# A change to a kernel

A Trainium2 kernel in raw Bass. Each change is traced through the code before it is run; then its result is given, and at the end why.

## The inputs

From the reference program:

~~~python
D_MODEL = 1024
BATCH = 1
SEQ = 512
DEPTH = 2
N_MEM = 256
N_MIXERS = 2
N_GLA = (DEPTH + 1) // 2
N_CONV = DEPTH // 2
GLA_HEADS = 4
GLA_DK = 128
GLA_DV = 256
GLA_QK = GLA_HEADS * GLA_DK
GLA_V = GLA_HEADS * GLA_DV
GLA_GATE_RANK = 16
GLA_GATE_NORM = 16.0
GLA_CHUNK = 64
CONV_CH = D_MODEL
CONV_WIDTH = 31
MEM_HEADS = 4
MEM_DH = 128
MEM_W = MEM_HEADS * MEM_DH
D_FF = 2816
ALPHA = (2 * DEPTH) ** 0.25
BETA = (8 * DEPTH) ** -0.25
LN_EPS = 1e-5
RMS_EPS = 1e-6
GLA_IN = 2 * GLA_QK + 2 * GLA_V + GLA_GATE_RANK + MEM_W
GLA_OUT_IN = GLA_V + MEM_W
CONV_IN = 2 * CONV_CH + MEM_W
CONV_OUT_IN = CONV_CH + MEM_W
kernel_name = "hybrid_gla_conformer_deepnorm_memory"
_drawn_inputs = setup_inputs
def setup_inputs(seed: int = 0) -> dict:
    key = jax.random.key(seed)
    ks = jax.random.split(key, 20)
    nrm = lambda k, shape, s: jax.random.normal(k, shape, jnp.float32) * s
    return {
        "x": nrm(ks[0], (BATCH, SEQ, D_MODEL), 1.0),
        "mem": nrm(ks[1], (BATCH, N_MEM, D_MODEL), 1.0),
        "ln_g": 1.0 + nrm(ks[2], (DEPTH, 3, D_MODEL), 0.01),
        "ln_b": nrm(ks[3], (DEPTH, 3, D_MODEL), 0.01),
        "ffn1_w_gu": nrm(ks[4], (DEPTH, D_MODEL, 2 * D_FF), D_MODEL ** -0.5),
        "ffn1_w_down": nrm(ks[5], (DEPTH, D_FF, D_MODEL), BETA * D_FF ** -0.5),
        "ffn2_w_gu": nrm(ks[6], (DEPTH, D_MODEL, 2 * D_FF), D_MODEL ** -0.5),
        "ffn2_w_down": nrm(ks[7], (DEPTH, D_FF, D_MODEL), BETA * D_FF ** -0.5),
        "mem_w_kv": nrm(ks[8], (DEPTH, D_MODEL, 2 * MEM_W), D_MODEL ** -0.5),
        "gla_w_in": nrm(ks[9], (N_GLA, D_MODEL, GLA_IN), D_MODEL ** -0.5),
        "gla_w_gate2": nrm(ks[10], (N_GLA, GLA_GATE_RANK, GLA_QK), GLA_GATE_RANK ** -0.5),
        "gla_b_gate": nrm(ks[11], (N_GLA, GLA_QK), 0.01),
        "gla_g_onorm": 1.0 + nrm(ks[12], (N_GLA, GLA_DV), 0.01),
        "gla_w_out": nrm(ks[13], (N_GLA, GLA_OUT_IN, D_MODEL), BETA * GLA_OUT_IN ** -0.5),
        "conv_w_in": nrm(ks[14], (N_CONV, D_MODEL, CONV_IN), D_MODEL ** -0.5),
        "conv_w_dw": nrm(ks[15], (N_CONV, CONV_WIDTH, CONV_CH), CONV_WIDTH ** -0.5),
        "conv_b_dw": nrm(ks[16], (N_CONV, CONV_CH), 0.01),
        "conv_ln_g": 1.0 + nrm(ks[17], (N_CONV, CONV_CH), 0.01),
        "conv_ln_b": nrm(ks[18], (N_CONV, CONV_CH), 0.01),
        "conv_w_out": nrm(ks[19], (N_CONV, CONV_OUT_IN, D_MODEL), BETA * CONV_OUT_IN ** -0.5),
    }
def setup_inputs(seed=0):
    import zlib
    import numpy as np
    out = dict(_drawn_inputs(seed))
    spreads = {}
    factors = {'gla_w_gate2': 3.108,
     'gla_b_gate': 24.252,
     'gla_g_onorm': 55.629,
     'conv_b_dw': 8.0,
     'conv_ln_g': 53.668,
     'conv_ln_b': 54.165,
     'mem': 3.328,
     'mem_w_kv': 3.24}
    for name, (base, spread) in spreads.items():
        noise = np.random.default_rng([zlib.crc32(name.encode()), seed]).standard_normal(out[name].shape)
        drawn = base * np.exp(spread * noise) if base else spread * noise
        out[name] = __import__('jax').numpy.asarray(drawn.astype(out[name].dtype))
    for name, factor in factors.items():
        out[name] = (out[name] * factor).astype(out[name].dtype)
    return out
~~~

## The kernel

This version passes the check below. Parts that the changes do not touch are left out, as marked.

~~~python
from contextlib import ExitStack
import concourse.bass as bass
from concourse import mybir
ALU = mybir.AluOpType
ACT = mybir.ActivationFunctionType
F32 = mybir.dt.float32
F32R = mybir.dt.float32r
I32 = mybir.dt.int32
AX_X = mybir.AxisListType.X
P = 128
SEQ = 512
D = 1024
DK = D // P
# ... lines 14 to 16 left out
FF = 2816
FK = FF // P
# ... lines 19 to 23 left out
WIDTH = 31
# ... lines 25 to 41 left out
N_FFN = FK + 16
FFN_N = [8, 70, 108, 168]
GLA_N, GLA_OUT_N = 46, 62
CONV_N, CONV_OUT_N = 146, 160
DIAG_N = CONV_N + 10
# ... lines 47 to 53 stand in the diff
LN_ROW = {0: 0, 1: 1, 2: 2, 3: 3, 5: 4, 6: 5}
HALVED = [6, 6, 6, 6, DK, 6, 6]
UNIT = [0, 2, 4, 6, 8, 9, 11]
# ... lines 57 to 68 left out
def x_base(ln, h=1):
    return DK * (UNIT[ln] + h + 1)
# ... lines 71 to 73 left out
    return range(TB) if HALVED[ln] == DK else range(2 * h, 2 * h + 2)
RES_BASE = [0, 8, 24, 32, 40, 40, 56]
RES_PER = {0: 1, 1: 2, 2: 1, 3: 1, 5: 2, 6: 1}
# ... lines 77 to 82 stand in the diff
        def views(*specs):
            got = []
            with ExitStack() as part:
                for n, (name, shape, dt) in enumerate(specs):
                    got.append(part.enter_context(nc.sbuf_tensor(name, shape, dt)))
            return got
        def sb(name, shape, dt=F32):
            return ctx.enter_context(nc.sbuf_tensor(name, shape, dt))
        w_tap_hi = sb("w_tap_hi", [P, 2 * WIDTH], F32R)
        w_tap_lo = sb("w_tap_lo", [P, 2 * WIDTH], F32R)
        tiny = sb("tiny", [P, 72])
        prm = sb("prm", [P, ROWS])
        w_dw = sb("w_dw", [P, DK * WIDTH])
# ... lines 96 to 101 left out
        xlo = sb("xlo", [P, DK, SEQ], F32R)
        u = sb("u", [P, DK, SEQ])
        raw = sb("raw", [P, 2, 8, 256])
# ... lines 105 to 110 stand in the diff
        act_out = [scratch[:, 7, :], scratch[:, 8, :]]
        diag_rstd = rstd
        mean_sq, sq_mean, var, rs = tiny[:, 0:8], tiny[:, 8:12], tiny[:, 12:16], tiny[:, 16:20]
        rms_v, rms_r, minus_half = tiny[:, 20:36], tiny[:, 36:52], tiny[:, 52:68]
        row_max, neg_max, row_sum, inv_sum = (small[:, 4 * i:4 * i + 4] for i in range(4))
        xin, mem_in, mem_hi, mem_lo, kv_t, kv_v, rows_in, dw_in = views(
            ("xin", [P, TB, D], F32), ("mem_in", [P, MB, D], F32),
            ("mem_hi", [P, DK, NMEM], F32R), ("mem_lo", [P, DK, NMEM], F32R),
            ("kv_t", [P, DEPTH, 8, NMEM], F32), ("kv_v", [P, DEPTH, MB, 512], F32),
            ("rows_in", [ROWS, P], F32), ("dw_in", [WIDTH, D], F32))
# ... lines 121 to 152 left out
        rows_loaded, mem_loaded, x_loaded, consts, gate_w_loaded = (
            sem(n) for n in ("rows_loaded", "mem_loaded", "x_loaded", "consts", "gate_w_loaded"))
        raw_loaded = [sem("raw_loaded0"), sem("raw_loaded1")]
        hi_ready, lo_ready, w_used = sem("hi_ready"), sem("lo_ready"), sem("w_used")
        tr_done, tr_evac = sem("tr_done"), sem("tr_evac")
        mem_hi_ready, mem_ready = sem("mem_hi_ready"), sem("mem_ready")
        kv_evac, kvv_done, kvv_evac, kv_stored, kv_loaded = (
            sem(n) for n in ("kv_evac", "kvv_done", "kvv_evac", "kv_stored", "kv_loaded"))
        silu_done, mul_done, h_hi_done, h_done = (
            sem(n) for n in ("silu_done", "mul_done", "h_hi_done", "h_done"))
        y_even, y_evac, res_done, u0_ready, u_acc, q_acc, sq_done = (
            sem(n) for n in ("y_even", "y_evac", "res_done", "u0_ready", "u_acc", "q_acc", "sq_done"))
        shift_mm, shift_ready, stats_mm, stat_step, var_ready, rs_ready, rstd_diag, mean_mm, rstd_mm = (
            sem(n) for n in ("shift_mm", "shift_ready", "stats_mm", "stat_step", "var_ready",
                             "rs_ready", "rstd_diag", "mean_mm", "rstd_mm"))
        y_half, u_half, sq_half, q_half = (sem(n) for n in ("y_half", "u_half", "sq_half", "q_half"))
        centred, normed, affine_done, x_hi_ready, x_ready = (
            sem(n) for n in ("centred", "normed", "affine_done", "x_hi_ready", "x_ready"))
        gla_evac, z_mm, gate_act, gate_chain, vt_mm, v_evac, exps, prods = (
            sem(n) for n in ("gla_evac", "z_mm", "gate_act", "gate_chain", "vt_mm", "v_evac",
                             "exps", "prods"))
        scores_mm, max_done, neg_max_done, p_exp, inv_done, p_norm, pt_mm, pt_evac, mo_mm, mo_hi_done, mo_done = (
            sem(n) for n in ("scores_mm", "max_done", "neg_max_done", "p_exp", "inv_done", "p_norm",
                             "pt_mm", "pt_evac", "mo_mm", "mo_hi_done", "mo_done"))
        kdt_mm, kdt_evac, att_mm, att_evac, ds_mm, state_done, o_mm, o_read, ss_done = (
            sem(n) for n in ("kdt_mm", "kdt_evac", "att_mm", "att_evac", "ds_mm", "state_done",
                             "o_mm", "o_read", "ss_done"))
        reset_done, att_clear = sem("reset_done"), sem("att_clear")
        rms_mm, rms_var, rms_rs, rms_diag, rms_bcast, y_scaled, y_ready, y_hi_done, y_done, gla_masks = (
            sem(n) for n in ("rms_mm", "rms_var", "rms_rs", "rms_diag", "rms_bcast", "y_scaled",
# ... lines 183 to 188 stand in the diff
        fin_mm, fin_act, fin_dve, out_stored = (sem(n) for n in ("fin_mm", "fin_act", "fin_dve", "out_stored"))
        block = ctx.enter_context(nc.Block())
        @block.sync
# ... lines 192 to 198 stand in the diff
            def ffn(f):
                layer, which = divmod(f, 2)
                w_gu = a["ffn1_w_gu" if which == 0 else "ffn2_w_gu"][layer].rearrange("(k p) n -> p k n", p=P)
                w_dn = a["ffn1_w_down" if which == 0 else "ffn2_w_down"][layer].rearrange("(k p) n -> p k n", p=P)
                n0 = FFN_N[f]
                if f == 0:
                    for i in range(FK // 2):
                        load(n0 + 2 * i, 0, cols(w_gu, i * 256))
                        load(n0 + 2 * i + 1, 1, cols(w_gu, i * 256 + FF))
                        if i < 2 * len(TAPS_K):
# ... lines 209 to 217 stand in the diff
                    for c, kc in enumerate(DOWN_K):
                        load(n0 + 4 * p + c, c % 2, cols(w_dn[:, k:k + kc, :], p * 256))
                        k += kc
            def diagonals(g):
                kc = TAPS_K[g]
                sp.wait_ge(w_used, DIAG_N + g - 1)
                for half, to in enumerate((whi, wlo)):
                    sp.dma_start(to[:, g % 2, 0:kc, :].bitcast(F32), diag_dram[g, half, :, 0:kc, :]).then_inc(diag_loaded[g % 2], 16)
            def out_proj(w, n0, free=None):
                w = w.rearrange("(k p) n -> p k n", p=P)
                wa, wb = w[:, B_K:B_K + A_K, :], w[:, 0:B_K, :]
                load(n0, 0, cols(wa, 0), free)
                load(n0 + 1, 1, cols(wa, 256), free)
                if free is not None:
# ... lines 232 to 239 left out
            def load_parameters():
                r0 = 0
                for name, rows in (("ln_g", DEPTH * 3 * DK), ("ln_b", DEPTH * 3 * DK), ("conv_b_dw", DK),
# ... lines 243 to 246 left out
                    sp.dma_start(rows_in[r0:r0 + rows, :], src).then_inc(rows_loaded, 16)
                    r0 += rows
                sp.dma_start(dw_in[:, :], a["conv_w_dw"][0]).then_inc(rows_loaded, 16)
            sp.dma_start(mem_in[:, :, :], a["mem"][0].rearrange("(b p) d -> p b d", p=P)).then_inc(mem_loaded, 16)
            for layer in range(DEPTH):
                w = a["mem_w_kv"][layer].rearrange("(k p) n -> p k n", p=P)
                for c in range(4):
                    n = KV_N + 4 * layer + c
                    load(n, n % 2, cols(w, c * 256))
                    if n == 1:
                        sp.dma_start(xin[:, :, :], a["x"][0].rearrange("(b p) d -> p b d", p=P)).then_inc(x_loaded, 16)
# ... lines 258 to 263 left out
            load(n + 2, 0, cols(w, 3344, P))
            load(n + 3, 1, cols(w, 3472, P))
            sp.wait_ge(x_ready, x_base(LN_FFN[0]) + DK)
            sp.wait_ge(kv_stored, 64)
            sp.dma_start(kv_of[0], kv_dram[0]).then_inc(kv_loaded, 16)
            with sp.Fori(0, 6) as i:
                load(n + 4 + 2 * i, 0, cols(w, i * 512))
                load(n + 5 + 2 * i, 1, cols(w, i * 512 + 256))
            out_proj(a["gla_w_out"][0], GLA_OUT_N)
            ffn(1)
# ... lines 274 to 290 stand in the diff
            out_proj(a["conv_w_out"][0], CONV_OUT_N, free=DIAG_N)
            ffn(3)
            to = out[0].rearrange("(b p) d -> p b d", p=P)
            for k in range(DK):
                sp.wait_ge(fin_act, k + 1)
                sp.dma_start(to[:, 0:2, k * P:(k + 1) * P], out_tok[:, k, 0:2, :]).then_inc(out_stored, 16)
            for k in range(DK):
                if k < 4:
                    sp.wait_ge(fin_dve, k + 1)
                else:
                    sp.wait_ge(fin_act, DK + k - 3)
                sp.dma_start(to[:, 2:4, k * P:(k + 1) * P], out_tok[:, k, 2:4, :]).then_inc(out_stored, 16)
            sp.wait_ge(out_stored, 16 * 2 * DK)
        @block.gpsimd
        def _(pool):
            def split_lo(n, s, kc=8, width=256, after_dve=False):
                pool.wait_ge(hi_ready, n + 1)
                if after_dve:
                    pool.wait_ge(lo_ready, n)
                nc.gpsimd.tensor_tensor(wlo[:, s, 0:kc, 0:width], raw[:, s, 0:kc, 0:width],
                                        whi[:, s, 0:kc, 0:width].bitcast(F32), ALU.subtract).then_inc(lo_ready, 1)
            def lo_of(base, ks, tok, lo, hi):
                for k in ks:
# ... lines 314 to 316 left out
                    nc.gpsimd.tensor_tensor(lo[:, k, tok], u[:, k, tok], hi[:, k, tok].bitcast(F32),
                                            ALU.subtract).then_inc(x_ready, 1)
# ... lines 319 to 322 left out
            def norm(ln):
# ... lines 324 to 326 left out
                lo_of(x_base(ln, 1), range(DK), tokens(ln, 1), xlo, xhi)
# ... lines 328 to 333 left out
            for k in range(DK):
                pool.wait_ge(mem_hi_ready, 2 * k + 2)
                nc.gpsimd.tensor_tensor(mem_lo[:, k, :], kv_t[:, 0, k, :],
# ... lines 337 to 343 stand in the diff
                g, kc = i // 2, TAPS_K[i // 2]
                if i:
                    pool.wait_ge(diag_stored, 16 * i)
                values = (w_tap_lo if i % 2 else w_tap_hi)[:, :].bitcast(F32).rearrange("p (t j) -> p j t", t=2)
# ... lines 348 to 387 left out
        def _(act):
            def split_hi(turn, s, kc=8, width=256, late=False, used=None):
                n = 2 * turn + s
                if isinstance(n, int) and n >= N_CHUNKS:
                    return
                if not isinstance(n, int) or n >= 2:
                    act.wait_ge(w_used, n - 1 if used is None else used)
                loads = turn + 1 if not isinstance(turn, int) or n < DIAG_N else turn - 1
                if late:
                    loads = turn - 1
                act.wait_ge(raw_loaded[s], 16 * loads)
                nc.scalar.copy(whi[:, s, 0:kc, 0:width], raw[:, s, 0:kc, 0:width]).then_inc(hi_ready, 1)
            def ffn_pair(f, i, nxt):
                t0 = FFN_N[f] // 2
                act.wait_ge(w_used, FFN_N[f] + 2 * i + 1)
                split_hi(t0 + i + 1, 0, 8 if nxt else DOWN_K[0], late=f == 3)
                for t in range(2):
                    if not isinstance(i, int) or f + i > 0:
                        act.wait_ge(h_done, FK * f + 2 * i)
                    nc.scalar.activation(act_out[t], bank[t][:, :], ACT.Silu).then_inc(silu_done, 1)
                act.wait_ge(w_used, FFN_N[f] + 2 * i + 2)
                split_hi(t0 + i + 1, 1, 8 if nxt else DOWN_K[1], late=f == 3)
                if isinstance(i, int) and f + i == 0:
                    act.wait_ge(kv_stored, 64)
# ... lines 412 to 417 stand in the diff
                    if d == 0:
                        act.wait_ge(u0_ready, ln + 1)
                    else:
                        act.wait_ge(y_evac, Y_BASE[ln] + d + 1)
                    if d >= 2:
                        act.wait_ge(q_acc, ACC_BASE[ln] + max(1, d - 2))
                    nc.scalar.activation(sq[t], u[:, d, :], ACT.Square).then_inc(sq_done, 1)
            def half_squares(ln, h, ds):
                tok = tokens(ln, h)
                for d in ds:
# ... lines 428 to 436 left out
            def spare_split_hi(f):
                n = FFN_N[f] + FK + 14
                act.wait_ge(w_used, FFN_N[f] + FK)
                act.wait_ge(raw_loaded[0], 16 * (n // 2 + 1 if f < 3 else n // 2 - 1))
                nc.scalar.copy(spare_hi[:, 0:DOWN_K[2], :], raw[:, 0, 0:DOWN_K[2], :]).then_inc(hi_ready, 1)
# ... lines 442 to 467 left out
            def affine(ln, h, ks, hi, g_row, b_row, func=ACT.Identity):
                tok, done = tokens(ln, h), DK * (UNIT[ln] + h)
                def rounded(k):
                    act.wait_ge(affine_done, done + k + 1)
                    nc.scalar.copy(hi[:, k, tok], u[:, k, tok]).then_inc(x_hi_ready, 1)
# ... lines 473 to 509 left out
            def probs_back(m, h):
# ... lines 511 to 515 left out
                nc.scalar.copy(probs_t[:, 0, :], bank[6][:, :]).then_inc(pt_evac, 1)
                if m == 1:
                    act.wait_ge(pt_mm, 2 * g + 2)
                    nc.scalar.copy(probs_t[:, 1, :], bank[7][:, :]).then_inc(pt_evac, 1)
            def mo_hi_copy(m, h):
                g = HEADS * m + h
                act.wait_ge(mo_mm, g + 1)
                nc.scalar.copy(mo_hi_of[m][:, h, :], bank[7][:, :]).then_inc(mo_hi_done, 1)
            def x_part(k0):
                for k in range(k0, k0 + 4):
                    act.wait_ge(tr_done, 1 + DK + k)
                    nc.scalar.copy(u[:, k, :], bank[4 + k % 4][:, :]).then_inc(tr_evac, 1)
                    act.wait_ge(tr_evac, 1 + k)
                    nc.scalar.copy(xhi[:, k, :], u[:, k, :]).then_inc(x_hi_ready, 1)
            for k in range(DK):
                act.wait_ge(tr_done, 1 + k)
                nc.scalar.copy(kv_t[:, 0, k, :], bank[4 + k % 4][:, 0:NMEM]).then_inc(mem_hi_ready, 1)
                act.wait_ge(mem_hi_ready, 2 * k + 1)
                nc.scalar.copy(mem_hi[:, k, :], kv_t[:, 0, k, :]).then_inc(mem_hi_ready, 1)
                if k % 4 == 3:
                    split_hi(0, k // 4)
            for n in range(8):
                act.wait_ge(w_used, n + 1)
                split_hi(n // 2 + 1, n % 2)
                for t in range(2):
                    if n == 0 and t == 0:
                        act.wait_ge(mem_ready, DK)
                    nc.scalar.copy(kv_t[:, n // 4, 2 * (n % 4) + t, :], bank[2 * (n % 2) + t][:, 0:NMEM]).then_inc(kv_evac, 1)
                if n < 2:
                    x_part(4 * n)
                if n == 2:
                    act.wait_ge(tr_done, 2 * DK + 1)
                    nc.scalar.copy(prm[:, :], bank[4][:, 0:ROWS]).then_inc(tr_evac, 1)
# ... lines 549 to 555 stand in the diff
            act.wait_ge(kvv_evac, 4)
            for layer in range(DEPTH):
                act.dma_start(kv_dram[layer, :, 0:1024],
# ... lines 559 to 564 left out
            def step(j, kc=8, width=256):
                act.wait_ge(w_used, GLA_N + j + 1)
# ... lines 567 to 587 left out
            def to_sbuf(dst, b):
                nc.scalar.copy(dst, bank[b][:, :]).then_inc(gla_evac, 1)
# ... lines 590 to 593 left out
            nc.scalar.copy(a_t, bank[2][0:RANK, :]).then_inc(gla_evac, 1)
# ... lines 595 to 602 left out
            for j in range(8):
                if j < 6:
                    step(4 + j)
                else:
                    act.wait_ge(w_used, GLA_N + 4 + j + 1)
# ... lines 608 to 626 left out
            def kd_evac(h):
                act.wait_ge(kdt_mm, h + 1)
                nc.scalar.copy(bk[:, h, :], bank[4][:, :]).then_inc(kdt_evac, 1)
            kd_evac(0)
            for h in range(HEADS):
                if h + 1 < HEADS:
                    kd_evac(h + 1)
                for e, tmp in ((0, exp_a), (1, exp_b)):
                    b = bank[2 * (h % 2) + e][:, :]
                    act.wait_ge(o_mm, 2 * h + e + 1)
                    nc.scalar.copy(u[:, 2 * h + e, :], b).then_inc(o_read, 1)
# ... lines 638 to 640 left out
            for j in range(4):
# ... lines 642 to 644 left out
                for k in (range(0, 4) if j == 2 else range(4, 8) if j == 3 else ()):
# ... lines 646 to 648 left out
                    nc.scalar.copy(y_hi[:, k, :], u[:, k, :]).then_inc(y_hi_done, 1)
# ... lines 650 to 653 left out
            def conv_step(j, kc=8):
                act.wait_ge(w_used, CONV_N + j + 1)
                split_hi(t0 + (j + 2) // 2, j % 2, kc)
            def a_copies(i):
                for t in range(2):
                    nc.scalar.copy(conv_in[:, 2 * i + t, PAD:PAD + SEQ], bank[t][:, :]).then_inc(conv_evac, 1)
            def sigmoids(i):
                if i:
                    act.wait_ge(glu_done, 2 * i)
                for t in range(2):
                    nc.scalar.activation(act_out[t], bank[2 + t][:, :], ACT.Sigmoid).then_inc(conv_evac, 1)
# ... lines 665 to 682 stand in the diff
                act.wait_ge(glu_done, 4 + t + 1)
# ... lines 684 to 712 stand in the diff
            ffn(3)
            ln = LN_FFN[3]
            def last_affine(h, *ks):
                affine(ln, h, ks, None, ROW_G + LN_ROW[ln] * DK, ROW_B + LN_ROW[ln] * DK)
            def to_tokens(h, ks):
                for k in ks:
                    act.wait_ge(fin_mm, DK * h + k + 1)
                    nc.scalar.copy(out_tok[:, k, 2 * h:2 * h + 2, :],
# ... lines 721 to 729 left out
        def _(dve):
            def split_lo(n, s, kc=8, width=256):
                dve.wait_ge(hi_ready, n + 1)
                if not isinstance(n, int) or n:
                    dve.wait_ge(lo_ready, n)
                nc.vector.tensor_tensor(wlo[:, s, 0:kc, 0:width], raw[:, s, 0:kc, 0:width],
                                        whi[:, s, 0:kc, 0:width].bitcast(F32), ALU.subtract).then_inc(lo_ready, 1)
            def ffn_pair(f, i, nxt=True):
                split_lo(FFN_N[f] + 2 * i + 2, 0, 8 if nxt else DOWN_K[0])
                for t in range(2):
                    dve.wait_ge(w_used, FFN_N[f] + 2 * i + 2)
                    dve.wait_ge(silu_done, FK * f + 2 * i + t + 1)
                    nc.vector.tensor_tensor(act_out[t], act_out[t], bank[2 + t][:, :], ALU.mult).then_inc(mul_done, 1)
                split_lo(FFN_N[f] + 2 * i + 3, 1, 8 if nxt else DOWN_K[1])
                for t in range(2):
                    dve.wait_ge(h_hi_done, FK * f + 2 * i + t + 1)
# ... lines 746 to 751 stand in the diff
                dve.wait_ge(y_evac, Y_BASE[ln] + d + 1)
                if isinstance(d, int) and d == 1:
# ... lines 754 to 758 left out
            def add_square(ln, d, t):
                dve.wait_ge(sq_done, Y_BASE[ln] + d + 1)
                if isinstance(d, int) and d == 1:
# ... lines 762 to 765 left out
            def take_shift(ln):
                dve.wait_ge(y_evac, Y_BASE[ln] + 1)
                dve.wait_ge(shift_ready, ln + 1)
                nc.vector.tensor_tensor(u[:, 0, :], u[:, 0, :], shift, ALU.subtract).then_inc(u0_ready, 1)
            def scaled_x(ln, d):
# ... lines 771 to 774 left out
                else:
                    nc.vector.scalar_tensor_tensor(out=u[:, d, :], in0=src[:, d, :], scalar=ALPHA, in1=shift,
                                                   op0=ALU.mult, op1=ALU.subtract).then_inc(res_done, 1)
# ... lines 778 to 781 left out
            def residual_pair(ln, p, n_used, coef, banks):
                for t in range(2):
# ... lines 784 to 790 left out
                    else:
                        dve.wait_ge(w_used, n_used)
# ... lines 793 to 799 left out
            def half_block(ln, h, d, n_used, coef, banks):
                tok, no = tokens(ln, h), half_no(ln, h, d)
                dve.wait_ge(res_done, RES_BASE[ln] + RES_PER[ln] * (d + 1))
                if h == 1 and d == 7:
                    dve.wait_ge(w_used, n_used)
# ... lines 805 to 822 left out
            def norm_by_halves(ln, n_used, coef, banks, n, width=256):
# ... lines 824 to 836 left out
                if n is not None:
                    split_lo(n + 1, 1, 8, width)
                norm(ln, 1)
            def spare_split_lo(n):
                dve.wait_ge(hi_ready, n + 1)
                dve.wait_ge(lo_ready, n)
                nc.vector.tensor_tensor(spare_lo[:, 0:DOWN_K[2], :], raw[:, 0, 0:DOWN_K[2], :],
                                        spare_hi[:, 0:DOWN_K[2], :].bitcast(F32), ALU.subtract).then_inc(lo_ready, 1)
# ... lines 845 to 850 stand in the diff
                    else:
                        split_lo(n0 + 4 * p + 2, 0, DOWN_K[2])
                    split_lo(n0 + 4 * p + 3, 1, DOWN_K[3])
                    if p < 3:
                        split_lo(n0 + 4 * p + 4, 0, DOWN_K[0])
                        residual_pair(ln, p, n0 + 4 * p + 4, 0.5, DOWN_BANKS[p])
                        split_lo(n0 + 4 * p + 5, 1, DOWN_K[1])
# ... lines 858 to 870 left out
            def norm(ln, h):
# ... lines 872 to 880 left out
                nc.vector.tensor_tensor(var[:, part], mean_sq[:, c0 + nb:c0 + 2 * nb], sq_mean[:, part],
                                        ALU.subtract).then_inc(stat_step, 1)
# ... lines 883 to 906 left out
            def maxima(m, h):
                g = HEADS * m + h
                for j in range(2):
                    dve.wait_ge(scores_mm, 2 * g + j + 1)
                    nc.vector.tensor_reduce(row_max[:, 2 * j:2 * j + 2],
                                            bank[4 + j][:, :].rearrange("p (b m) -> p b m", b=2),
                                            AX_X, ALU.max).then_inc(max_done, 1)
                dve.wait_ge(max_done, 2 * g + 2)
                nc.vector.tensor_scalar(neg_max, row_max, -MEM_SCALE, None, ALU.mult).then_inc(neg_max_done, 1)
            def normalise(m, h):
                g = HEADS * m + h
                probs = pp_of[m][:, 0:1024].rearrange("p (b m) -> p b m", b=TB)
                dve.wait_ge(p_exp, 4 * g + 4)
                nc.vector.reciprocal(inv_sum, row_sum).then_inc(inv_done, 1)
                dve.wait_ge(inv_done, g + 1)
                for b in range(TB):
                    nc.vector.tensor_scalar(probs[:, b, :], probs[:, b, :], inv_sum[:, b:b + 1], None,
                                            ALU.mult).then_inc(p_norm, 1)
# ... lines 925 to 931 left out
            def mo_lo_part(m, h):
                dve.wait_ge(mo_hi_done, HEADS * m + h + 1)
                nc.vector.tensor_tensor(mo_lo_of[m][:, h, :], bank[7][:, :], mo_hi_of[m][:, h, :].bitcast(F32),
                                        ALU.subtract).then_inc(mo_done, 1)
# ... lines 936 to 938 left out
            dve.wait_ge(x_ready, x_base(LN_FFN[0]) + DK)
# ... lines 940 to 942 left out
            def gate(h):
# ... lines 944 to 947 left out
                nc.vector.tensor_tensor(gate_t, gate_t, exp_a, ALU.subtract).then_inc(gate_chain, 1)
                dve.wait_ge(gate_chain, 3 * h + 3)
                nc.vector.tensor_tensor_scan(bk[:, h, :], reset, gate_t, 0.0, ALU.mult, ALU.add).then_inc(gate_chain, 1)
            def decayed(h):
# ... lines 952 to 957 left out
                nc.vector.tensor_tensor(gate_t.rearrange("p (c s) -> p c s", s=CHUNK),
                                        b_h[:, :, CHUNK - 1:CHUNK].to_broadcast([P, NCH, CHUNK]), b_h,
                                        ALU.subtract).then_inc(prods, 1)
# ... lines 961 to 1020 left out
            for h in range(HEADS):
# ... lines 1022 to 1030 left out
                for k in (2 * h, 2 * h + 1):
                    dve.wait_ge(y_hi_done, k + 1)
                    nc.vector.tensor_tensor(y_lo[:, k, :], u[:, k, :], y_hi[:, k, :].bitcast(F32),
# ... lines 1034 to 1039 stand in the diff
                dve.wait_ge(conv_evac, c_evac)
                for t in range(2):
                    nc.vector.tensor_tensor(conv_in[:, 2 * i + t, PAD:PAD + SEQ], conv_in[:, 2 * i + t, PAD:PAD + SEQ],
                                            act_out[t], ALU.mult).then_inc(glu_done, 1)
            def cin_lo_parts():
                for t in range(2):
                    dve.wait_ge(cin_hi_done, t + 1)
# ... lines 1047 to 1058 stand in the diff
                            nc.vector.tensor_scalar(u[:, c, :], src, w, prm[:, ROW_BDW + c:ROW_BDW + c + 1],
                                                    ALU.mult, ALU.add).then_inc(taps_done, 1)
                        else:
                            dve.wait_ge(taps_done, 2 * WIDTH * i + 2 * (j - 1) + t + 1)
                            nc.vector.scalar_tensor_tensor(out=u[:, c, :], in0=src, scalar=w, in1=u[:, c, :],
                                                           op0=ALU.mult, op1=ALU.add).then_inc(taps_done, 1)
                    for step, *which in between.get(j, ()):
                        step(*which)
            def take_out_shift(i):
                for t in range(2):
                    d = 2 * i + t
                    if d == 0:
                        take_shift(LN_CONV)
# ... lines 1072 to 1108 stand in the diff
            residual_out(LN_CONV_OUT, CONV_OUT_N)
            ffn(3)
            for k in range(4):
# ... lines 1112 to 1115 left out
        def _(pe):
            def mm3(to, s, k, t, hi, lo, start, stop):
                w = slice(t * P, t * P + P)
                nc.tensor.matmul(to, whi[:, s, k, w], hi, start=start, stop=False)
                nc.tensor.matmul(to, whi[:, s, k, w], lo, start=False, stop=False)
                return nc.tensor.matmul(to, wlo[:, s, k, w], hi, start=False, stop=stop)
            def mm3_half(h, to, w_hi, w_lo, k, t, hi, lo, k_in, start, stop):
                w, tok = slice(t * P, t * P + P), slice(HALF * h, HALF * h + HALF)
                nc.tensor.matmul(to[:, tok], w_hi[:, k, w], hi[:, k_in, tok], start=start, stop=False, skip_group_check=True)
# ... lines 1125 to 1132 stand in the diff
                    for k in range(DK):
                        for t, b in enumerate(banks):
                            last = mm3(bank[b][:, :], s, k, t, xhi[:, k, :], xlo[:, k, :], k == 0, k == DK - 1)
                last.then_inc(w_used, 1)
            def by_halves(s, banks, hi, lo, ready, start):
                for k in range(DK + 1):
                    if k < DK:
                        pe.wait_ge(x_hi_ready, ready + k + 1)
                        for t, b in enumerate(banks):
                            for half in (whi, wlo):
                                nc.tensor.matmul(bank[b][:, :], half[:, s, k, t * P:t * P + P], hi[:, k, 0:SEQ],
                                                 start=(start and k == 0 and half is whi), stop=False)
                    if k:
                        pe.wait_ge(x_ready, ready + k)
# ... lines 1147 to 1176 left out
            def fed_half(ln, h, s, banks):
                tok, base = tokens(ln, h), x_base(ln, h)
                for k in range(DK + 1):
# ... lines 1180 to 1185 left out
                    if k:
                        pe.wait_ge(x_ready, base + k)
# ... lines 1188 to 1193 left out
            def first_chunks(ln, n, banks0, banks1):
                for h in range(2):
                    pe.wait_ge(lo_ready, n + 1)
                    last = fed_half(ln, h, 0, banks0)
                    if h:
                        last.then_inc(w_used, 1)
                    else:
                        pe.wait_ge(lo_ready, n + 2)
# ... lines 1202 to 1207 left out
                    if h:
                        last.then_inc(w_used, 1)
            def ffn_pair(f, i, between=None):
                n = FFN_N[f] + 2 * i
                if not isinstance(i, int):
                    pe.wait_ge(silu_done, FK * f + 2 * i)
# ... lines 1214 to 1219 left out
                if not isinstance(i, int):
                    pe.wait_ge(mul_done, FK * f + 2 * i)
                chunk(n + 1, 1, (2, 3))
            def down_pair(f, p):
                ln, n = LN_FFN[f], FFN_N[f] + FK + 4 * p
                k0 = 0
                for c, kc in enumerate(DOWN_K):
                    pe.wait_ge(lo_ready, n + c + 1)
                    if p == 0:
                        pe.wait_ge(h_done, FK * f + k0 + kc)
# ... lines 1230 to 1482 left out
            for h in range(HEADS):
# ... lines 1484 to 1489 left out
                for e in range(2):
                    to = bank[2 * (h % 2) + e]
                    if h >= 2:
                        pe.wait_ge(o_read, 4 * (h - 2) + 2 * e + 2)
                    cols = slice(h * 256 + e * P, h * 256 + (e + 1) * P)
# ... lines 1495 to 1532 left out
            def diag_chunk(g):
                pe.wait_ge(diag_loaded[g % 2], 32 * (g // 2 + 1))
                if g == 0:
                    pe.wait_ge(cin_done, 2)
                    pe.wait_ge(conv_evac, 20)
                for j in range(TAPS_K[g]):
                    tap = 8 * g + j
                    for t in range(2):
                        last = mm3(bank[2 + t][:, :], g % 2, j, t, cin_hi[:, t, tap:tap + SEQ], cin_lo[:, t, tap:tap + SEQ],
                                   tap == 0, tap == WIDTH - 1)
                last.then_inc(w_used, 1)
# ... lines 1544 to 1550 stand in the diff
            pe.wait_ge(conv_evac, 9)
            scores(1, 0)
            pe.wait_ge(conv_evac, 10)
            conv_chunk(6)
            transposes(1, 0)
            pe.wait_ge(conv_evac, 12)
# ... lines 1557 to 1563 left out
            pe.wait_ge(conv_evac, 18)
# ... lines 1565 to 1575 left out
            pe.wait_ge(shift_ready, LN_CONV + 1)
            out_a(LN_CONV_OUT, CONV_OUT_N, 0, 1, mo_hi_c, mo_lo_c)
            pe.wait_ge(conv_evac, 22)
# ... lines 1579 to 1625 left out
~~~

## The check

Each version is built for the chip and then run in the instruction-level simulator with its race detector on. The run must end, and the outputs must be finite and agree with the reference within bounds. A version can fail by a data race, a semaphore race, a deadlock, NaN or inf, wrong values, a read of memory that it has not written, or a refusal by the build. The simulator fills memory that was never written with NaN and refuses most reads of bytes that still belong to an earlier tile.

## Change 1, to the kernel above

~~~diff
--- before.py
+++ after.py
@@ -47,7 +47,9 @@
 N_CHUNKS = 206
 DOWN_K = [4, 4, 7, 7]
 A_K, B_K = 4, 8
-PE_C = 6
+PE_C = 4
+EARLY = 10
+CONV_COLS = [0, D, 256, D + 256, 2 * D, 2 * D + 256, 512, 512 + D, 768, 768 + D]
 TAPS_K = [8, 8, 8, 7]
 LN_FFN = [0, 2, 3, 6]
 LN_GLA_OUT, LN_CONV, LN_CONV_OUT = 1, 4, 5
@@ -77,6 +79,7 @@
 def build(nc, a, out):
     kv_dram = nc.dram_tensor("kv_scratch", (DEPTH, P, 2048), F32, kind="Internal").ap()
     diag_dram = nc.dram_tensor("diag_scratch", (len(TAPS_K), 2, P, 8, 2 * P), F32, kind="Internal").ap()
+    lo_dram = nc.dram_tensor("lo_scratch", (EARLY, 2, P, 4, 256), F32, kind="Internal").ap()
     with ExitStack() as ctx:
         def sem(name):
             return ctx.enter_context(nc.semaphore(name))
@@ -105,6 +108,8 @@
         whi = sb("whi", [P, 2, 8, 256], F32R)
         wlo = sb("wlo", [P, 2, 8, 256], F32R)
         diag_tmp, = views(("diag_tmp", [P, 8, 2 * P], F32R))
+        early_raw, early_hi, early_lo = views(
+            ("early_raw", [P, 4, 256], F32), ("early_hi", [P, 4, 256], F32R), ("early_lo", [P, 4, 256], F32R))
         scratch = sb("scratch", [P, 9, SEQ])
         usum, qsum, shift, delta, rstd = (scratch[:, i, :] for i in range(5))
         sq = [scratch[:, 5, :], scratch[:, 6, :]]
@@ -183,6 +188,9 @@
                              "y_ready", "y_hi_done", "y_done", "gla_masks"))
         diag_built, diag_stored = sem("diag_built"), sem("diag_stored")
         diag_loaded = [sem("diag_loaded0"), sem("diag_loaded1")]
+        early_loaded, early_hi_done, early_done, early_stored = (
+            sem(n) for n in ("early_loaded", "early_hi_done", "early_done", "early_stored"))
+        conv_lo_loaded = [sem("conv_lo_loaded0"), sem("conv_lo_loaded1")]
         conv_evac, glu_done, taps_done, conv_pad, tap_split, cin_hi_done, cin_done = (
             sem(n) for n in ("conv_evac", "glu_done", "taps_done", "conv_pad", "tap_split",
                              "cin_hi_done", "cin_done"))
@@ -192,7 +200,10 @@
         def _(sp):
             def load(n, s, src, free=None):
                 if not isinstance(n, int) or n >= 2:
-                    sp.wait_ge(lo_ready, n - 1 if free is None else free)
+                    if free is None:
+                        sp.wait_ge(lo_ready, n - 1)
+                    else:
+                        sp.wait_ge(hi_ready, free)
                 sp.dma_start(raw[:, s, 0:src.shape[1], 0:src.shape[2]], src).then_inc(raw_loaded[s], 16)
             def cols(w, c0, width=256):
                 return w[:, :, bass.ds(c0, width)]
@@ -209,9 +220,30 @@
                             sp.wait_ge(diag_built, i + 1)
                             sp.dma_start(diag_dram[i // 2, i % 2], diag_tmp[:, :, :].bitcast(F32)).then_inc(diag_stored, 16)
                 else:
-                    with sp.Fori(0, FK // 2) as i:
+                    def gate_and_up(i):
                         load(n0 + 2 * i, 0, cols(w_gu, i * 256))
                         load(n0 + 2 * i + 1, 1, cols(w_gu, i * 256 + FF))
+                    def early_load(e):
+                        sp.dma_start(early_raw[:, :, :], cols(w_conv[:, 4 * (f - 1):4 * f, :], e * 256)).then_inc(early_loaded, 16)
+                    def early_store(e):
+                        to = lo_dram[bass.ds(e, 1), f - 1].rearrange("e p k n -> p (e k) n")
+                        sp.dma_start(to, early_lo[:, :, :].bitcast(F32)).then_inc(early_stored, 16)
+                    w_conv = a["conv_w_in"][0].rearrange("(k p) n -> p k n", p=P)
+                    if f < 3:
+                        gate_and_up(0)
+                        gate_and_up(1)
+                        sp.wait_ge(x_ready, x_base((LN_GLA_OUT, LN_FFN[1])[f - 1]) + DK)
+                        early_load(0)
+                        with sp.Fori(2, FK // 2) as i:
+                            gate_and_up(i)
+                            sp.wait_ge(early_done, EARLY * (f - 1) + i)
+                            early_store(i - 2)
+                            early_load(i - 1)
+                        sp.wait_ge(early_done, EARLY * f + 1)
+                        early_store(EARLY - 1)
+                    else:
+                        with sp.Fori(0, FK // 2) as i:
+                            gate_and_up(i)
                 n0 += FK
                 with sp.Fori(0, 4) as p:
                     k = 0
@@ -274,17 +306,17 @@
             ffn(2)
             w = a["conv_w_in"][0].rearrange("(k p) n -> p k n", p=P)
             n = CONV_N
-            with sp.Fori(0, 2) as i:
-                load(n + 2 * i, 0, cols(w, i * 256))
-                load(n + 2 * i + 1, 1, cols(w, i * 256 + D))
-            load(n + 4, 0, cols(w, 2 * D))
-            load(n + 5, 1, cols(w, 2 * D + 256))
+            for j in range(4):
+                load(n + j, j % 2, cols(w, CONV_COLS[j]))
             sp.wait_ge(x_ready, x_base(LN_FFN[2]) + DK)
             sp.dma_start(kv_of[1], kv_dram[1]).then_inc(kv_loaded, 16)
-            load(n + 6, 0, cols(w, 768))
-            load(n + 7, 1, cols(w, 768 + D))
-            load(n + 8, 0, cols(w, 512))
-            load(n + 9, 1, cols(w, 512 + D))
+            sp.wait_ge(early_stored, 16 * (2 * EARLY + 1))
+            for j in range(2, 10):
+                sp.wait_ge(w_used, n + j - 1)
+                sp.dma_start(wlo[:, j % 2, :, :].rearrange("p (e k) n -> p e k n", e=2).bitcast(F32),
+                             lo_dram[CONV_COLS[j] // 256].rearrange("e p k n -> p e k n")).then_inc(conv_lo_loaded[j % 2], 16)
+                if j < 8:
+                    load(n + j + 2, j % 2, cols(w, CONV_COLS[j + 2]), free=n + j + 1)
             sp.wait_ge(diag_stored, 16 * 2 * len(TAPS_K))
             diagonals(0)
             diagonals(1)
@@ -337,7 +369,7 @@
                                         mem_hi[:, k, :].bitcast(F32), ALU.subtract).then_inc(mem_ready, 1)
             lo_of(0, range(DK), slice(0, SEQ), xlo, xhi)
             pool.wait_ge(tap_split, 1)
-            nc.gpsimd.tensor_tensor(w_tap_lo[:, :], w_dw[:, PE_C * WIDTH:DK * WIDTH], w_tap_hi[:, :].bitcast(F32),
+            nc.gpsimd.tensor_tensor(w_tap_lo[:, :], w_dw[:, PE_C * WIDTH:(PE_C + 2) * WIDTH], w_tap_hi[:, :].bitcast(F32),
                                     ALU.subtract).then_inc(tap_split, 1)
             pool.wait_ge(tap_split, 2)
             for i in range(2 * len(TAPS_K)):
@@ -412,6 +444,9 @@
                 for t in range(2):
                     act.wait_ge(mul_done, FK * f + 2 * i + t + 1)
                     nc.scalar.copy(h_hi[:, bass.ds(2 * i + t, 1), :], act_out[t].rearrange("p (a s) -> p a s", a=1)).then_inc(h_hi_done, 1)
+                if f in (1, 2) and not (isinstance(i, int) and i == 0):
+                    act.wait_ge(early_loaded, 16 * (EARLY * (f - 1) + i))
+                    nc.scalar.copy(early_hi[:, :, :], early_raw[:, :, :]).then_inc(early_hi_done, 1)
             def squares(ln, p):
                 for t in range(2):
                     d = 2 * p + t
@@ -549,7 +584,7 @@
                     act.wait_ge(tr_done, 2 * DK + 2)
                     nc.scalar.copy(w_dw[:, :], bank[5][:, 0:DK * WIDTH]).then_inc(tr_evac, 1)
                     act.wait_ge(tr_evac, DK + 2)
-                    nc.scalar.copy(w_tap_hi[:, :], w_dw[:, PE_C * WIDTH:DK * WIDTH]).then_inc(tap_split, 1)
+                    nc.scalar.copy(w_tap_hi[:, :], w_dw[:, PE_C * WIDTH:(PE_C + 2) * WIDTH]).then_inc(tap_split, 1)
             for j in range(4):
                 act.wait_ge(kvv_done, j + 1)
                 nc.scalar.copy(kv_v[:, j // 2, j % 2, :], bank[4 + j][:, :]).then_inc(kvv_evac, 1)
@@ -665,18 +700,20 @@
             for i in range(2):
                 conv_step(2 * i)
                 a_copies(i)
+                act.wait_ge(w_used, CONV_N + 2 * i + 2)
+                sigmoids(i)
                 conv_step(2 * i + 1)
-                sigmoids(i)
             for c in range(2):
                 conv_step(4 + c)
                 for t in range(2):
                     nc.scalar.copy(qm_c[:, 2 * c + t, :], bank[2 * c + t][:, :]).then_inc(conv_evac, 1)
             exps_of(1, 0)
             conv_step(6)
-            a_copies(3)
+            a_copies(2)
             probs_back(1, 0)
+            act.wait_ge(w_used, CONV_N + 8)
+            sigmoids(2)
             conv_step(7)
-            sigmoids(2)
             mo_hi_copy(1, 0)
             exps_of(1, 1)
             for t in range(2):
@@ -684,29 +721,30 @@
                 nc.scalar.copy(cin_hi[:, t, :], conv_in[:, PE_C + t, :]).then_inc(cin_hi_done, 1)
             act.sem_inc(hi_ready, len(TAPS_K))
             act.wait_ge(w_used, DIAG_N - 1)
-            a_copies(2)
+            a_copies(3)
             probs_back(1, 1)
             act.wait_ge(w_used, DIAG_N)
             sigmoids(3)
             shift_copy(LN_CONV, 0)
             mo_hi_copy(1, 1)
             exps_of(1, 2)
+            squares(LN_CONV, 0)
             probs_back(1, 2)
-            squares(LN_CONV, 0)
+            squares(LN_CONV, 1)
             mo_hi_copy(1, 2)
             exps_of(1, 3)
-            squares(LN_CONV, 1)
             split_hi(CONV_OUT_N // 2, 0, A_K)
             probs_back(1, 3)
-            split_hi(CONV_OUT_N // 2, 1, A_K)
+            act.wait_ge(w_used, DIAG_N + len(TAPS_K))
             for t in range(2):
                 c = PE_C + t
                 nc.scalar.activation(u[:, c, :], bank[2 + t][:, :], ACT.Identity,
                                      bias=prm[:, ROW_BDW + c:ROW_BDW + c + 1]).then_inc(conv_evac, 1)
             mo_hi_copy(1, 3)
+            split_hi(CONV_OUT_N // 2, 1, A_K)
             squares(LN_CONV, 2)
+            squares(LN_CONV, 3)
             split_hi(CONV_OUT_N // 2 + 1, 0, B_K)
-            squares(LN_CONV, 3)
             split_hi(CONV_OUT_N // 2 + 1, 1, B_K)
             affine(LN_CONV, 0, range(DK), c_hi, ROW_CG, ROW_CB, ACT.Silu)
             out_proj(LN_CONV_OUT, CONV_OUT_N)
@@ -746,6 +784,11 @@
                     nc.vector.tensor_tensor(h_lo[:, bass.ds(2 * i + t, 1), :], act_out[t].rearrange("p (a s) -> p a s", a=1),
                                             h_hi[:, bass.ds(2 * i + t, 1), :].bitcast(F32),
                                             ALU.subtract).then_inc(h_done, 1)
+                if f in (1, 2) and not (isinstance(i, int) and i == 0):
+                    dve.wait_ge(early_hi_done, EARLY * (f - 1) + i)
+                    dve.wait_ge(early_stored, 16 * (EARLY * (f - 1) + i))
+                    nc.vector.tensor_tensor(early_lo[:, :, :], early_raw[:, :, :], early_hi[:, :, :].bitcast(F32),
+                                            ALU.subtract).then_inc(early_done, 1)
             def blk(x, d):
                 return x[:, bass.ds(d, 1), :].rearrange("p a s -> p (a s)")
             def add_sum(ln, d):
@@ -845,6 +888,8 @@
             def residual_ffn(f, ln, n0):
                 if f == 0:
                     dve.wait_ge(diag_stored, 16 * 2 * len(TAPS_K))
+                elif f < 3:
+                    dve.wait_ge(early_stored, 16 * (EARLY * f + 1))
                 for p in range(4):
                     if p == 3:
                         spare_split_lo(n0 + 14)
@@ -1034,6 +1079,8 @@
                                             ALU.subtract).then_inc(y_done, 1)
             split_lo(GLA_OUT_N + 2, 0)
             residual_out(LN_GLA_OUT, GLA_OUT_N)
+            dve.sem_inc(early_done, 1)
+            dve.sem_inc(early_stored, 16)
             ffn(1)
             ffn(2)
             def glu(i, c_evac):
@@ -1047,12 +1094,12 @@
                     nc.vector.tensor_tensor(cin_lo[:, t, :], conv_in[:, PE_C + t, :], cin_hi[:, t, :].bitcast(F32),
                                             ALU.subtract).then_inc(cin_done, 1)
             def after_diagonals():
-                dve.sem_inc(lo_ready, len(TAPS_K))
+                dve.sem_inc(lo_ready, 8 + len(TAPS_K))
             def taps(i, between):
                 dve.wait_ge(glu_done, (2, 4, 8)[i])
                 for j in range(WIDTH):
                     for t in range(2):
-                        c = 2 * i + t
+                        c = (0, 2, 6)[i] + t
                         src = conv_in[:, c, j:j + SEQ]
                         w = w_dw[:, c * WIDTH + j:c * WIDTH + j + 1]
                         if j == 0:
@@ -1072,37 +1119,36 @@
                         continue
                     nc.vector.tensor_tensor(u[:, d, :], u[:, d, :], shift, ALU.subtract).then_inc(y_evac, 1)
                     add_sum(LN_CONV, d)
+            def pe_blocks():
+                dve.wait_ge(conv_evac, 22)
+                take_out_shift(2)
             def add_squares(i):
                 if i:
                     add_square(LN_CONV, 2 * i, 0)
                 add_square(LN_CONV, 2 * i + 1, 1)
             dve.wait_ge(x_ready, x_base(LN_FFN[2]) + DK)
             dve.wait_ge(conv_pad, 1)
-            n0 = CONV_N
-            split_lo(n0 + 2, 0)
-            split_lo(n0 + 3, 1)
             glu(0, 4)
-            taps(0, {7: [(split_lo, n0 + 4, 0)], 14: [(split_lo, n0 + 5, 1), (glu, 1, 8)], 20: [(split_lo, n0 + 6, 0)],
-                     25: [(maxima, 1, 0)], 27: [(split_lo, n0 + 7, 1)], 28: [(normalise, 1, 0)]})
+            taps(0, {14: [(glu, 1, 8)], 29: [(maxima, 1, 0)]})
             dve.wait_ge(taps_done, 2 * WIDTH)
             dve.sem_inc(y_evac, 1)
-            taps(1, {5: [(split_lo, n0 + 8, 0)],
-                     14: [(maxima, 1, 1), (mo_lo_part, 1, 0), (split_lo, n0 + 9, 1), (glu, 3, 16), (normalise, 1, 1)],
-                     17: [(cin_lo_parts,), (after_diagonals,)], 27: [(mo_lo_part, 1, 1), (maxima, 1, 2)],
-                     30: [(normalise, 1, 2), (glu, 2, 20)]})
+            taps(1, {2: [(normalise, 1, 0)], 15: [(maxima, 1, 1), (glu, 2, 16), (mo_lo_part, 1, 0)],
+                     18: [(cin_lo_parts,), (after_diagonals,), (normalise, 1, 1)]})
             dve.wait_ge(taps_done, 4 * WIDTH)
+            glu(3, 20)
+            mo_lo_part(1, 1)
+            maxima(1, 2)
             take_out_shift(0)
+            normalise(1, 2)
             take_out_shift(1)
-            taps(2, {6: [(mo_lo_part, 1, 2), (maxima, 1, 3)], 8: [(add_squares, 0)],
-                     10: [(normalise, 1, 3)], 16: [(add_squares, 1)], 19: [(split_lo, CONV_OUT_N, 0, A_K)],
-                     25: [(split_lo, CONV_OUT_N + 1, 1, A_K), (mo_lo_part, 1, 3)]})
+            taps(2, {6: [(add_squares, 0)], 13: [(mo_lo_part, 1, 2), (maxima, 1, 3)], 15: [(normalise, 1, 3)],
+                     18: [(add_squares, 1)], 25: [(split_lo, CONV_OUT_N, 0, A_K)], 28: [(mo_lo_part, 1, 3)],
+                     29: [(pe_blocks,)], 30: [(split_lo, CONV_OUT_N + 1, 1, A_K)]})
             dve.wait_ge(taps_done, 6 * WIDTH)
-            take_out_shift(2)
-            dve.wait_ge(conv_evac, 22)
             take_out_shift(3)
             add_squares(2)
+            add_squares(3)
             split_lo(CONV_OUT_N + 2, 0)
-            add_squares(3)
             norm(LN_CONV, 0)
             split_lo(CONV_OUT_N + 3, 1)
             dve.wait_ge(x_ready, x_base(LN_CONV, 0) + DK)
@@ -1125,8 +1171,9 @@
                 nc.tensor.matmul(to[:, tok], w_hi[:, k, w], lo[:, k_in, tok], start=False, stop=False, skip_group_check=True)
                 return nc.tensor.matmul(to[:, tok], w_lo[:, k, w], hi[:, k_in, tok], start=False, stop=stop,
                                         skip_group_check=True)
-            def chunk(n, s, banks, ready=None):
-                pe.wait_ge(lo_ready, n + 1)
+            def chunk(n, s, banks, ready=None, split=True):
+                if split:
+                    pe.wait_ge(lo_ready, n + 1)
                 if ready is not None:
                     last = by_halves(s, banks, xhi, xlo, ready, True)
                 else:
@@ -1544,7 +1591,9 @@
             def conv_chunk(j, read=None):
                 if read is not None:
                     pe.wait_ge(conv_evac, read)
-                chunk(n0 + j, j % 2, (2 * (j % 2), 2 * (j % 2) + 1))
+                pe.wait_ge(hi_ready, n0 + j + 1)
+                pe.wait_ge(conv_lo_loaded[j % 2], 16 * (j // 2))
+                chunk(n0 + j, j % 2, (2 * (j % 2), 2 * (j % 2) + 1), split=False)
             first_chunks(LN_FFN[2], n0, (0, 1), (2, 3))
             for j in range(2, 6):
                 conv_chunk(j, 2 * (j - 1))
~~~

### Trace

Step 1. The hunks in order.
- Constants: `PE_C` goes from 6 to 4; `EARLY = 10` and `CONV_COLS` are added.
- `lo_dram`: a new DRAM scratch of shape (10, 2, P, 4, 256).
- `early_raw, early_hi, early_lo`: three `views` of 4096 bytes per partition each, placed before `scratch`.
- Semaphores: `early_loaded, early_hi_done, early_done, early_stored` and two `conv_lo_loaded`.
- sync `load`: with `free` set, the wait moves from `lo_ready` to `hi_ready`.
- sync `ffn`: for f = 1, 2 the Fori is replaced by two plain trips, an `x_ready` wait, `early_load(0)`, a Fori from 2 to 11 with a store and a load, then a wait and a last store. f = 3 keeps the plain Fori.
- sync conv: low parts come from `lo_dram` into `wlo`; loads for j ≥ 4 wait on `hi_ready`.
- gpsimd and scalar: `w_tap_lo` and `w_tap_hi` take two channels from `PE_C`.
- scalar `ffn_pair`: a copy into `early_hi` for i ≥ 1 when f is 1 or 2.
- scalar conv: `sigmoids`, `a_copies`, `squares` and `split_hi` are reordered; three `w_used` waits are added.
- vector `ffn_pair`: a subtract into `early_lo` at the end of the pair for i ≥ 1.
- vector `residual_ffn`: waits on `early_stored` for f = 1, 2. Two `sem_inc` come before `ffn(1)`.
- vector conv: taps order, `after_diagonals` adds 8 + 4, `pe_blocks` is added.
- tensor: `chunk` gets `split`; `conv_chunk` waits on `hi_ready` and `conv_lo_loaded`.

Step 2. Tap shapes. `w_tap_hi` is [P, 62], and `PE_C * WIDTH:(PE_C + 2) * WIDTH` is 124:186, 62 wide. This closes.

Step 3. Do the three views collide with anything? `views` leaves its stack at once, so the next `sb`, `scratch` (9 × 2048 = 18432 bytes), would overlay them. The views span 12288 bytes, blocks 0 to 5 of `scratch`: `usum, qsum, shift, delta, rstd` and `sq[0]`. `act_out` is blocks 7 and 8, outside. The first early load waits for `x_ready` at `x_base(LN_GLA_OUT) + DK` = 8·(2+2) + 8 = 40, the end of the preceding norm, and `residual_ffn` waits for `early_stored` at 16·(EARLY·f + 1). Both sides of the overlay are held apart, as far as the printed lines show.

Step 4. Early handshake, first trips, f = 1. `dve.sem_inc(early_done, 1)` and `dve.sem_inc(early_stored, 16)` set 1 and 16. Sync issues `early_load(0)`, so `early_loaded` becomes 16. Scalar pair i = 1 waits for 16·(0+1) = 16 and copies; `early_hi_done` is 1. Vector waits for `early_hi_done` 1 and `early_stored` 16 (already there), subtracts, and `early_done` is 2. Sync at loop i = 2 waits for 2, stores 0, loads 1. Each buffer is freed by the count before it is overwritten: `early_raw` and `early_hi` by `early_done`, `early_lo` by `early_stored`. One DMA per semaphore is in flight, so the DMA page's warning about shared counts is met.

Step 5. Is the bias on `early_stored` a mixed increment that could pass a wait too soon? Store 0 needs `early_done` 2, hence the vector subtract of pair 1, which itself follows the `sem_inc` on that queue. The order is fixed.

Step 6. Middle trip, sync i = 5, f = 1, n0 = 70. `gate_and_up(5)` loads chunks 80 and 81, waiting for `lo_ready` 79 and 80. Vector pair i splits chunks 70 + 2i + 2 and + 3, so pair 3 splits 78 and 79 and gives `lo_ready` 80. Sync then waits for `early_done` 5, four real subtracts, the last in pair 4. Pair 4 needs chunks 80 and 81, which sync has just issued. The trip proceeds.

Step 7. Last loop trip, i = 10. `gate_and_up(10)` loads chunks 90 and 91, the last gate and up chunks of ffn 1. Sync waits for `early_done` 10: nine subtracts, finished in pair 9. Pair 9 splits chunks 90 and 91, already issued. Then `early_store(8)` and `early_load(9)`. This trip closes too.

Step 8. After the loop: `sp.wait_ge(early_done, EARLY * f + 1)` then `early_store(EARLY - 1)`. For f = 1 the wait is 11. Who gives the eleventh count? One comes from `sem_inc`, and the rest from vector pairs 1 to 10, one each. So 11 needs the subtract of pair 10, which is the last statement block of that pair on the vector queue.

What does pair 10 need first? Vector pair 10 opens with `split_lo(FFN_N[f] + 2 * i + 2, 0, 8 if nxt else DOWN_K[0])`, chunk 70 + 22 = 92, and then chunk 93 with `DOWN_K[1]`. Chunk 92 is n0 + FK, the first down-projection chunk. `split_lo` waits for `hi_ready` 93. Scalar pair 10 supplies that through `split_hi(t0 + i + 1, 0, ...)` with t0 = 35: turn 46, n = 92, loads = 47, so `act.wait_ge(raw_loaded[0], 16 * 47)`, 752.

Who brings `raw_loaded[0]` to 752? Slot 0 has had the even chunks 0 to 90, that is 46 loads, or 736. The 47th is `load(n0 + 4 * p + c, c % 2, ...)` with p = 0, c = 0, in the `sp.Fori(0, 4)` that follows `n0 += FK`. In sync's program that load stands after the `early_done` 11 wait.

Step 9. The cycle is therefore: sync waits for vector's tenth subtract; vector waits for `hi_ready` 93; scalar waits for `raw_loaded[0]` 752; sync alone can issue that load, and it is stopped. Can scalar or vector pass by another path? Scalar's `early_hi` copy for i = 10 also stands after the `split_hi`, in the same stream. Another increment of `early_done` would break it, but the only ones printed are the `sem_inc` and the pair's subtract. Could pair 10 avoid the split? The `nxt` argument only changes `kc` from 8 to a `DOWN_K` entry, with no branch around the split. The pair calls are in left-out lines, but the eleven pairs are fixed by FK // 2 and by the 22 chunks per ffn. If fewer early pairs ran, the count 11 would not arrive at all. In the earlier code the down loads followed the Fori with no such wait, waiting only for `lo_ready` n − 1.

Step 10. The remaining places, briefly. The stop is in ffn 1, so ffn 2 and the conv hunks are not reached. The conv low loads wait for `early_stored` 16·21, one bias plus twenty stores, which agrees. `after_diagonals` adds 12 to `lo_ready`: the 8 dropped splits of conv chunks 2 to 9 and the four diagonals, which agrees. `conv_lo_loaded[j % 2]` at 16·(j // 2) gives 16 for j = 2 and 64 for j = 8, which agrees with four loads per slot. `pe_blocks` waits for `conv_evac` 22 before shifting blocks 4 and 5, which fits `PE_C = 4`. The new operands are SBUF float tensors on scalar and vector and transfers between DRAM and SBUF, both ways, on the sync queue; no rule is seen to be broken.

Step 11. Weighing. The overlay and the counts hold up. The wait placed before the down-projection loads closes a three-way cycle on every schedule, with no dependence on timing. No earlier race or build fault was found on the printed lines. The forecast is that the run stops in ffn 1 with sync, scalar and vector waiting on each other.

Verdict before the run: it deadlocks (chance of passing: 4 in 100).

### Result

The version deadlocked.

~~~text
DeadlockException: Deadlock detected!
simulate(): machine quiescent with 9 timeline(s) still parked — deadlock:
  Core 0: DVE waits for ACT, ACT waits for SP, SP waits for DVE.
  The program has branches, so an instruction said to be still to come may never run.
  Core 0: DVE is stuck at I-3680 (EventSemaphore, just before kernel.py:773): hi_ready (Sem107) is 92 and must be >= 93. ACT I-1848 (TensorCopy, kernel.py:431) would add 1, but ACT is stuck at it; 78 more instructions would add to it.
  Core 0: ACT is stuck at I-1848 (TensorCopy, kernel.py:431): raw_loaded0 (Sem105) is 736 and must be >= 752. SP I-295 (DMACopy, kernel.py:207) would add 16, but comes 5 instructions after I-280, where SP is stuck; 18 more instructions would add to it.
  Core 0: SP is stuck at I-280 (DMACopy, kernel.py:230): early_done (Sem194) is 10 and must be >= 11. DVE I-3697 (TensorTensor, kernel.py:790) would add 1, but comes 11 instructions after I-3680, where DVE is stuck; 2 more instructions would add to it.
  Core 0: PL is stuck at I-825 (TensorTensor, kernel.py:354): var_ready (Sem134) is 4 and must be >= 5. DVE I-3827 (TensorScalarPtr, kernel.py:929) would add 1, but comes 98 instructions after I-3680, where DVE is stuck; 8 more instructions would add to it.
  Core 0: PE is stuck at I-8659 (EventSemaphore, just before kernel.py:1165):
~~~

## Trying a fix

Steps 8 and 9 found this cycle. DVE needs `hi_ready` 93 (has 92), ACT needs `raw_loaded0` 752 (has 736), and SP needs `early_done` 11 (has 10). The last store must follow the first down loads but precede the p = 1 loads, because `residual_ffn` waits for it.

~~~diff
--- before.py
+++ after.py
@@ -240,15 +240,19 @@
                             early_store(i - 2)
                             early_load(i - 1)
-                        sp.wait_ge(early_done, EARLY * f + 1)
-                        early_store(EARLY - 1)
                     else:
                         with sp.Fori(0, FK // 2) as i:
                             gate_and_up(i)
                 n0 += FK
-                with sp.Fori(0, 4) as p:
+                def down(p):
                     k = 0
                     for c, kc in enumerate(DOWN_K):
                         load(n0 + 4 * p + c, c % 2, cols(w_dn[:, k:k + kc, :], p * 256))
                         k += kc
+                if f in (1, 2):
+                    down(0)
+                    sp.wait_ge(early_done, EARLY * f + 1)
+                    early_store(EARLY - 1)
+                with sp.Fori(1 if f in (1, 2) else 0, 4) as p:
+                    down(p)
             def diagonals(g):
                 kc = TAPS_K[g]
~~~

In ffn 1 chunks 92 to 95 wait only for `lo_ready` 91 to 94, and vector pair 10 reaches 94 before its early subtract. That subtract gives `early_done` 11, and the store gives `early_stored` 176 before chunk 96 is loaded. Ffn 2 repeats this with 21 and 336. The stopped run never reached the conv hunks, whose reordered waits and overlays rest partly on left-out lines, so a hidden second fault is the main risk. Chance of passing: 77 in 100.

The patched version passed the check.

The run confirms that every wait is met, ffn 2 and the conv hunks included, and that outputs agree; the patched version was not run on a chip. The patch cures the fault. It gives up only the last store's place ahead of the down loads; chunk 96 onward still queue behind it. Ffn 2 had the same slip, and the shared code mends it. The overlay and each conv hunk were not tested alone.

## Why change 1 failed

The rule comes from the code: sync, scalar and vector each issue in order, so where one queue issues both, a load that a wait's own producer needs must stand before that wait. Before the change the down loads followed the gate and up loop with no `early_done` wait between. The hang guide of the Trainium skill lists an unsatisfiable set of semaphore waits as a cause of hangs, so a chip would hang too; not run there.

The trace in hindsight. Steps 8 and 9 decided it, and their values agree with the message.

Step 8 leaned on the left-out pair calls; the message confirms that the pair which splits chunk 92 runs. Step 3's overlay relied partly on left-out norm lines. The patched version keeps that overlay, the biased counts and the conv hunks of step 10, and the check accepts them, which settles nothing for a chip. No second fault showed.

To carry over. When a wait is added to the load queue after a software-pipelined loop, check whether the last trip of the consumers already needs the next phase's first loads (here chunks 92 and 93), and whether those loads stand before the wait.
